# A change to a kernel

A Trainium2 kernel in raw Bass. Each change is traced through the code before it is run; then its result is given, and at the end why.

## The inputs

From the reference program:

~~~python
D_MODEL = 1024
BATCH = 1
SEQ = 512
DEPTH = 2
CTX_LEN = 256
GRID_W = 64
N_EVEN = (DEPTH + 1) // 2
N_ODD = DEPTH // 2
N_MOD = 6
EPS = 1e-6
MIX_WIDTH = D_MODEL
FOURIER_WIDTH = MIX_WIDTH // 2
FOURIER_GROUPS = 4
FOURIER_GROUP_DIM = FOURIER_WIDTH // FOURIER_GROUPS
GLA_HEADS = 4
GLA_VAL_WIDTH = MIX_WIDTH - FOURIER_WIDTH
GLA_DV = GLA_VAL_WIDTH // GLA_HEADS
GLA_DK = GLA_DV // 2
GLA_KEY_WIDTH = GLA_HEADS * GLA_DK
GLA_GATE_RANK = 16
GLA_GATE_TEMP = 16.0
GLA_CHUNK = 64
EVEN_SPLITS = [FOURIER_WIDTH,
               FOURIER_WIDTH + GLA_KEY_WIDTH,
               FOURIER_WIDTH + 2 * GLA_KEY_WIDTH,
               FOURIER_WIDTH + 2 * GLA_KEY_WIDTH + GLA_VAL_WIDTH,
               FOURIER_WIDTH + 2 * GLA_KEY_WIDTH + 2 * GLA_VAL_WIDTH]
EVEN_IN_WIDTH = EVEN_SPLITS[-1] + GLA_GATE_RANK
HEAD_DIM = 128
ATT_HEADS = D_MODEL // HEAD_DIM
ATT_KV_HEADS = 2
ATT_GROUP = ATT_HEADS // ATT_KV_HEADS
Q_WIDTH = ATT_HEADS * HEAD_DIM
Q_BLOCK = 128
CONV_W = 3
def setup_inputs(seed=0):
    out = dict(first_inputs(seed))
    for name, value in second_inputs(seed + 1).items():
        if name != "x":
            out[name + "_2"] = value
    return out
def setup_inputs(seed=0):
    import zlib
    import numpy as np
    out = dict(_drawn_inputs(seed))
    spreads = {}
    factors = {'g_gla_out': 2.735,
     'g_q': 7.678,
     'g_k': 8.0,
     'rw_lnx_g_2': 3.693,
     'rw_lnx_b_2': 5.011,
     'hg_lb_logits_2': 2.741,
     'hg_norm_g_2': 3.788}
    for name, (base, spread) in spreads.items():
        noise = np.random.default_rng([zlib.crc32(name.encode()), seed]).standard_normal(out[name].shape)
        drawn = base * np.exp(spread * noise) if base else spread * noise
        out[name] = jnp.asarray(drawn.astype(out[name].dtype))
    for name, factor in factors.items():
        out[name] = (out[name] * factor).astype(out[name].dtype)
    return out
~~~

## The kernel

This version passes the check below. Parts that the changes do not touch are left out, as marked.

~~~python
from contextlib import ExitStack
from math import exp
import concourse.bass as bass
from concourse import mybir
F32 = mybir.dt.float32
I32 = mybir.dt.int32
ALU = mybir.AluOpType
ACT = mybir.ActivationFunctionType
AX = mybir.AxisListType
MUL, ADD, SUB = ALU.mult, ALU.add, ALU.subtract
P = 128
D = 1024
KD = D // P
LAT, CTX = 512, 256
T = LAT + CTX
# ... lines 16 to 19 left out
KF = DFF // P
# ... lines 21 to 23 left out
NE = 64
# ... lines 25 to 32 left out
COL = {}
# ... lines 34 to 38 left out
OFF = {}
# ... lines 40 to 42 left out
    OFF[_name] = _at
    _at += _n
BIG = _at
BIG_N = 25600
STAT_N = 5500
STAT = BIG + BIG_N
ARENA = STAT + STAT_N
def stage(nc, name, names, early=None):
    st = ExitStack()
    sems = {n: nc.alloc_semaphore(f"{name}_{n}") for n in names.split()}
    sems.update(early or {})
    st.callback(nc.all_engine_barrier)
    st.callback(lambda: nc.clear_and_free_semaphores(list(sems.values())))
    return st, sems
class Count:
    def __init__(self, eng, sem, base=0):
        self.eng, self.sem, self.base, self.n = eng, sem, base, 0
    def done(self, ins):
        ins.then_inc(self.sem, 1)
        self.n += 1
        return ins
    def wait(self):
        self.eng.wait_ge(self.sem, self.base + self.n)
    def link(self, ins):
        self.done(ins)
        self.wait()
def kernel_program(nc, io):
    top = ExitStack()
    with top:
        ar = top.enter_context(nc.sbuf_tensor("arena", [P, ARENA], F32))
        ps = top.enter_context(nc.psum_tensor("psum", [P, 8, 512], F32))
        def at(off, *dims):
            n = 1
            for d in dims:
                n *= d
            v = ar[:, off:off + n]
            if len(dims) == 2:
                v = v.rearrange("p (a b) -> p a b", a=dims[0])
            if len(dims) == 3:
                v = v.rearrange("p (a b c) -> p a b c", a=dims[0], b=dims[1])
            return v
# ... lines 84 to 93 left out
        H = m["at"](BIG, KF, T)
# ... lines 95 to 102 left out
        up = Feed(nc, "up0", io["w_ffn_up"][0], KD)
# ... lines 104 to 113 left out
        up = Feed(nc, "up1", io["w_ffn_up"][1], KD)
        project(nc, m, "ato", ato, m["A"], [LAT] * KD, residual(m, LAT, 1, 2), squares=LAT, then=up)
        down = Feed(nc, "dn1", io["w_ffn_down"][1], KF)
        ffn_up(nc, m, 1, LAT, up, Norm(m, LAT, 3, (1, 3)), down)
        rwp = Feed(nc, "rwp", io["w_in_2"][0:15], KD)
        ctx = {"ctx": nc.alloc_semaphore("ctx2")}
        project(nc, m, "dn1", down, H, [LAT] * KD, residual(m, LAT, 1, 5), squares=LAT, then=rwp,
# ... lines 121 to 123 left out
        project(nc, m, "rwp", rwp, m["A"], sizes, rwkv_in(m, sizes), norm=Norm(m, T, 4, (2, 0)))
        gates, masks = {"gw": nc.alloc_semaphore("rw_gw")}, {"mk": nc.alloc_semaphore("rw_mk")}
        rwkv_keys(nc, m, lambda sp: load_rwkv_gates(sp, m, io, {**gates, **masks}))
        rwkv_gates(nc, m, io, gates)
        rwkv_scan(nc, m, io, masks)
        hgp = Feed(nc, "hgp", io["w_in_2"][15:35], KD)
        rwkv_out(nc, m, io, hgp)
# ... lines 131 to 137 stand in the diff
        project(nc, m, "out", out, m["A"], [LAT] * KD, residual(m, LAT, 2, 2), squares=LAT,
                also=lambda sp: router_tables(sp, m, io, early))
        norm_only(nc, m, "n7", Norm(m, LAT, 5, (2, 3)))
        router(nc, m, io, early)
        experts(nc, m, io)
        final_norm(nc, m, "n8", COL["gfin_2"], io=io)
MOD_PASS = 2048
MOD_PASSES = MT * P // MOD_PASS
def modulations(nc, m, io, then):
    NS = 3
    KH = KD // 2
    NP = 3 * MOD_PASSES
    CH = 2 * NP
    st, s = stage(nc, "mod", "const x zero sc mm rows tr ev own sq ss " + " ".join(f"w{u}" for u in range(NS)))
    slots = m["at"](BIG, NS, KH, MOD_PASS)
    cols, ps, mod, gsc, ident = m["cols"], m["ps"], m["mod"], m["gsc"], m["ident"]
# ... lines 154 to 156 left out
    with st, nc.Block() as block:
        @block.sync
        def _(sp):
            sp.dma_start(cols, io["cols"]).then_inc(s["const"], 16)
            for n in range(CH):
                u = n % NS
                if n >= NS:
                    sp.wait_ge(s["mm"], n - NS + 1)
                sp.dma_start(slots[:, u, :, :].rearrange("p k n -> p (k n)"),
                             io["w_mod_r"][n * P:(n + 1) * P, :]).then_inc(s[f"w{u}"], 16)
            then.begin(m, sp)
# ... lines 168 to 183 left out
        def _(act):
            act.wait_ge(s["const"], 16)
            act.wait_ge(s["zero"], 1)
            cv = cols[:, COL["c"]:COL["c"] + 4 * KD].rearrange("p (g v k) -> p g k v", g=2, v=2)
            act.activation(silu_c[:, 0, :, 0:2], cv[:, 0, :, :], ACT.Silu)
            act.activation(silu_c[:, 1, :, 0:2], cv[:, 1, :, :], ACT.Silu).then_inc(s["sc"], 1)
            for n in range(NP):
                act.wait_ge(s["mm"], 2 * n + 2)
                if n >= 2:
                    act.wait_ge(s["tr"], n - 1)
                act.activation(rows[:, n % 2, :], ps[:, n % 2, :], ACT.Copy).then_inc(s["rows"], 1)
        @block.tensor
        def _(pe):
            def turn(n):
# ... lines 198 to 203 left out
                t.then_inc(s["tr"], 1)
            pe.wait_ge(s["sc"], 1)
# ... lines 206 to 224 left out
        def _(dve):
# ... lines 226 to 232 left out
            for n in range(NP):
                l, t = n // MOD_PASSES, n % MOD_PASSES
                dve.wait_ge(s["tr"], n + 1)
# ... lines 236 to 280 left out
class Norm:
# ... lines 282 to 285 left out
        self.rstd = m["misc"][:, RSTD:RSTD + self.tiles]
# ... lines 287 to 294 left out
    def act(self, act, s):
# ... lines 296 to 299 left out
            act.activation(self.root[:, 0:self.tiles], m["ps"][:, 6, 0:self.tiles], ACT.Sqrt, scale=1.0 / D,
                           bias=m["misc"][:, 0:1]).then_inc(s["nrt"], 1)
        for k in range(KD):
            act.wait_ge(s["nxn"], k + 1)
            for j, a, b in [(0, 0, LAT)] + ([(1, LAT, T)] if self.n == T else []):
                o = act.activation(m["A"][:, k, a:b], self.xn[:, k % 2, a:b], ACT.Identity,
                                   scale=m["gsc"][:, self.gsc, j * KD + k:j * KD + k + 1],
# ... lines 307 to 320 left out
        mm = pe.matmul(m["ps"][:, 6, t:t + 1], ss[:, t * P:(t + 1) * P], m["ones"][:, 0:1], start=True, stop=True)
# ... lines 322 to 324 left out
        mm = pe.matmul(m["ps"][:, 6 + t // 4, t % 4 * P:(t % 4 + 1) * P], rstd[:, t:t + 1].to_broadcast([P, P]), m["ident"],
                       start=True, stop=True)
    mm.then_inc(s["nbc"], 1)
def project(nc, m, name, feed, src, sizes, evac, norm=None, squares=None, then=None, also=None):
    st, s = stage(nc, name, Norm.SEMS + "mm act dve own sq ss", feed.sems)
    ps, kt, N = m["ps"], feed.kt, feed.n
# ... lines 331 to 334 left out
        def _(sp):
            feed.rest(m, sp, s["mm"])
            if also is not None:
                also(sp)
            if then is not None:
                then.behind(m, sp, feed, s["mm"])
# ... lines 341 to 396 left out
def residual(m, n, layer, which):
    def evac(t):
        def run(dve, s, b):
            for j, a, e in ([(0, 0, LAT), (1, LAT, T)] if n == T else [(0, 0, LAT)]):
                x = m["X"][:, t, a:e]
                g = m["mod"][:, layer, j, which * KD + t:which * KD + t + 1]
                ins = dve.scalar_tensor_tensor(x, m["ps"][:, 2 * b + j, 0:e - a], g, x, MUL, ADD)
# ... lines 404 to 406 left out
def ffn_up(nc, m, layer, n, feed, norm, then):
    N = 2 * KF
    st, s = stage(nc, f"up{layer}", Norm.SEMS + "mm cv tp own sl hv", feed.sems)
    ps, A, cols, at = m["ps"], m["A"], m["cols"], m["at"]
    H = at(BIG, KF, T)
# ... lines 412 to 419 left out
        def _(sp):
            feed.rest(m, sp, s["mm"])
            then.behind(m, sp, feed, s["mm"])
# ... lines 423 to 475 left out
    st, s = stage(nc, name, Norm.SEMS)
    with st, nc.Block() as block:
        @block.tensor
        def _(pe):
            norm.pe(pe, s)
        @block.scalar
        def _(act):
            norm.act(act, s)
        @block.vector
        def _(dve):
            norm.dve(dve, s)
def final_norm(nc, m, name, gain, ctx=None, io=None):
    st, s = stage(nc, name, "nsum nrt nrs nbc x sq ss cx cs y", ctx)
    X, ps, misc, at = m["X"], m["ps"], m["misc"], m["at"]
    ss, sq, root = at(NRM_SS, T), at(NRM_SQ, 2, T), at(NRM_RT, 8)
    rstd = misc[:, RSTD:RSTD + 4]
    bank = 6 if io is None else 0
    with st, nc.Block() as block:
        @block.sync
        def _(sp):
            if io is not None:
                for k in range(KD):
                    sp.wait_ge(s["x"], k + 1)
                    sp.dma_start(io["out"][k * P:(k + 1) * P, :], X[:, k, 0:LAT]).then_inc(s["y"], 16)
                sp.wait_ge(s["y"], 16 * KD)
        @block.tensor
        def _(pe):
            if io is None:
                sums_to_tokens(pe, m, s, 4)
            pe.wait_ge(s["nrs"], 1)
            roots_to_columns(pe, m, s, rstd, 4)
# ... lines 507 to 552 left out
EV_CUM = EV_Z + T
EV_TMP = EV_CUM + 4 * T
def fourier(nc, m, io):
    st, s = stage(nc, "fft", "tab g gc o oc")
    at, ps, A = m["at"], m["ps"], m["A"]
# ... lines 558 to 560 left out
    cc, sc = at(o + 8 * LAT, 2, CTX), at(o + 8 * LAT + 2 * CTX, 2, CTX)
    f = at(o + 8 * LAT + 4 * CTX, 2 * P)
    G = at(o + 8 * LAT + 4 * CTX + 2 * P, TT, 2 * P)
    with st, nc.Block() as block:
        @block.sync
        def _(sp):
            sp.dma_start(f, io["dft128"]).then_inc(s["tab"], 16)
            for dst, src in ((cl, "cos_lat"), (sl, "sin_lat"), (cc, "cos_ctx"), (sc, "sin_ctx")):
                sp.dma_start(dst, io[src].rearrange("(k p) n -> p k n", p=P)).then_inc(s["tab"], 16)
# ... lines 570 to 591 left out
        def _(act):
            for g in range(4):
                act.wait_ge(s["g"], g + 1)
                if g:
                    act.wait_ge(s["o"], g)
                act.activation(G.rearrange("p t c -> p (t c)"),
                               ps[:, 0:3, :].rearrange("p a c -> p (a c)"), ACT.Copy).then_inc(s["gc"], 1)
        @block.vector
        def _(dve):
            for g in range(4):
                b = 3 + 2 * (g % 2)
                dve.wait_ge(s["o"], g + 1)
                dve.tensor_copy(A[:, g, :], ps[:, b:b + 2, :].rearrange("p a c -> p (a c)")[:, 0:T]
                                ).then_inc(s["oc"], 1)
def gla_gates(nc, m, io):
    st, s = stage(nc, "glg", "w pre a own")
    at, ps, cols = m["at"], m["ps"], m["cols"]
    wg = at(OFF["W"], 2, 256)
    z = at(EV_Z, T)
    cum = at(EV_CUM, 4, T)
    t1, t2 = at(OFF["W"] + 512, T), at(OFF["W"] + 512 + T, T)
    with st, nc.Block() as block:
        @block.sync
        def _(sp):
            sp.dma_start(wg[0:16, :, :], io["w_gla_gate"].rearrange("d r n -> r d n")).then_inc(s["w"], 16)
        @block.tensor
        def _(pe):
            pe.wait_ge(s["w"], 16)
            for n in range(4):
                lhsT = wg[0:16, n // 2, (n % 2) * P:(n % 2 + 1) * P]
                pe.matmul(ps[:, 2 * n, :], lhsT, z[0:16, 0:LAT], start=True, stop=True)
                pe.matmul(ps[:, 2 * n + 1, 0:CTX], lhsT, z[0:16, LAT:T], start=True, stop=True).then_inc(s["pre"], 1)
        @block.scalar
        def _(act):
            a = Count(act, s["a"])
            for n in range(4):
                b = cols[:, COL["bgate"] + n:COL["bgate"] + n + 1]
                act.wait_ge(s["pre"], n + 1)
                if n:
                    act.wait_ge(s["own"], 3 * n)
                a.link(act.activation(t1, pair_banks(ps, n, T), ACT.Abs, bias=b))
                a.link(act.activation(t1, t1, ACT.Exp, scale=-1.0))
                a.link(act.activation(t1, t1, ACT.Ln, bias=m["misc"][:, 3:4]))
        @block.vector
        def _(dve):
            own = Count(dve, s["own"])
            for n in range(4):
                b = cols[:, COL["bgate"] + n:COL["bgate"] + n + 1]
                dve.wait_ge(s["a"], 3 * n + 1)
                own.link(dve.tensor_scalar(t2, pair_banks(ps, n, T), b, 0.0, ADD, ALU.min))
                dve.wait_ge(s["a"], 3 * n + 3)
                own.link(dve.tensor_tensor(t2, t2, t1, SUB))
                own.link(running_sum(dve, m["rst128"], t2, cum[:, n, :], n // 2))
def running_sum(dve, reset, src, dst, backward):
    if backward:
        return dve.tensor_tensor_scan(dst[:, ::-1], reset, src[:, ::-1], 0.0, MUL, ADD)
    return dve.tensor_tensor_scan(dst, reset, src, 0.0, MUL, ADD)
ROUNDS = [(0, 2, 1, 4, 0), (2, 4, 1, 0, 0), (6, 6, -1, 5, 1)]
HG_IN = BIG
HG_CUM = BIG + 20 * T
# ... lines 652 to 659 stand in the diff
    return m["at"](off, n, T)[:, :, bass.ds(col, w)]
def gated_scan(nc, m, name, cfg, io):
    st, s = stage(nc, name, "tab ref exps vb hat tr trc sc sm o0 o1 zs0 zs1 upd0 upd1 z0 z1 oev own init qc er fown")
    at, ps = m["at"], m["ps"]
    NP, C, sc_, NC = cfg["pairs"], cfg["C"], cfg["scale"], P // cfg["C"]
    ZW = 512 // NP
    o = cfg["base"]
    bufs = {}
    for n, w in (("mu", P), ("ml", P), ("pref", NC * NP), ("dl", NC * NP), ("nref", NC * NP), ("erl", 2 * NC * NP),
                 ("elp", NP), ("st", 8 * P if NP == 4 else 4 * P), ("ep", NP * P), ("en", NP * P)):
        bufs[n], o = o, o + w
    w0 = OFF["W"]
# ... lines 672 to 674 left out
    masks = [at(bufs["mu"], P).bitcast(I32), at(bufs["ml"], P).bitcast(I32)]
# ... lines 676 to 680 left out
    ep, en, qh, kh = (at(bufs[n], NP, P) for n in ("ep", "en", "qh", "kh"))
# ... lines 682 to 687 left out
    chunks = [list(range(NC)), list(range(NC))[::-1]]
    lastcol = [C - 1, 0]
    def rounds(e, body, before=None):
        for j, (first, count, step, t0, d) in enumerate(ROUNDS):
# ... lines 692 to 702 left out
    def after(e, sem, count):
        if not isinstance(count, int) or count:
            e.wait_ge(s[sem], count)
    with st, nc.Block() as block:
        @block.sync
        def _(sp):
            for j in range(2):
                sp.dma_start(masks[j], io["masks"][cfg["masks"][j]]).then_inc(s["tab"], 16)
            sp.dma_start(bm, io["blockmask"][:, 0:ZW] if NP == 4 else io["blockmask2"]).then_inc(s["tab"], 16)
        def pe_body(pe, n, col, d, nxt):
# ... lines 713 to 716 left out
            pe.wait_ge(s["hat"], n + 1)
            for p in range(NP):
                mm = pe.transpose(ps[:, 0, p * P:(p + 1) * P], kh[:, p, :], m["ident"])
            mm.then_inc(s["tr"], 1)
# ... lines 721 to 725 left out
            mm.then_inc(s["sc"], 1)
            pe.wait_ge(s["sm"], n + 1)
            pe.wait_ge(s["trc"], n + 1)
# ... lines 729 to 760 left out
        def act_front(act, n, col, d):
            after(act, "tr", n)
            act.activation(vb, tiles_at(m, cfg["v"], 4, col), ACT.Copy).then_inc(s["vb"], 1)
            act.wait_ge(s["ref"], n + 1)
# ... lines 765 to 767 left out
            cum = at(cfg["cum"][d], NP * T)
# ... lines 769 to 785 left out
        def dve_refs(dve, n, col, d):
            own = Count(dve, s["fown"], n)
            after(dve, "exps", n)
            cum = cfg["cum"][d]
# ... lines 790 to 806 left out
        def dve_body(dve, n, col, d, nxt):
# ... lines 808 to 832 left out
            dst = tiles_at(m, cfg["o"], 4, col)
# ... lines 834 to 841 left out
        def _(pe):
            rounds(pe, pe_body)
        @block.scalar
        def _(act):
            act_front(act, *first_round)
            rounds(act, act_body)
# ... lines 848 to 863 left out
def gla_out(nc, m, then):
    st, s = stage(nc, "glo", "sq mm rt rs sr a b fin own")
    at, ps = m["at"], m["ps"]
    O = at(OFF["A"] + 4 * T, 4, T)
# ... lines 868 to 872 left out
    ps = m["ps"]
    with st, nc.Block() as block:
        @block.sync
        def _(sp):
            then.begin(m, sp)
# ... lines 878 to 894 left out
        def _(pe):
            for h in range(heads):
                b = 2 * (h % 2)
                pe.wait_ge(s["sq"], h + 1)
                if h >= 2:
                    pe.wait_ge(s["rt"], h - 1)
                mm = pe.matmul(ps[:, b, :], ones, sq[:, h % 2, 0:LAT], start=True, stop=True)
                if n == T:
                    mm = pe.matmul(ps[:, b + 1, 0:CTX], ones, sq[:, h % 2, LAT:T], start=True, stop=True)
                mm.then_inc(s["mm"], 1)
        @block.vector
        def _(dve):
            own = Count(dve, s["own"])
            for h in range(heads):
                dve.wait_ge(s["rt"], h + 1)
                x = rs[:, h % 2, 0:n]
                own.link(dve.reciprocal(x, x))
                own.link(dve.tensor_tensor(O[:, h, 0:n], O[:, h, 0:n], x, MUL))
                dve.wait_ge(s["sr"], h + 1)
                dve.scalar_tensor_tensor(O[:, h, 0:n], O[:, h, 0:n], gain(h), r[:, h, 0:n], MUL, MUL
                                         ).then_inc(s["fin"], 1)
def qk_norm_rope(nc, m, io):
    st, s = stage(nc, "qkn", "tab sq mm rt g rot own fin vt")
    at, ps, cols = m["at"], m["ps"], m["cols"]
    qkv = at(BIG, 12, T)
    flat = at(BIG, 12 * T)
    W = OFF["W"]
# ... lines 922 to 924 left out
    def after(e, sem, count):
        if not isinstance(count, int) or count:
            e.wait_ge(s[sem], count)
    with st, nc.Block() as block:
        @block.sync
        def _(sp):
            sp.dma_start(cos, io["rope_cos"]).then_inc(s["tab"], 16)
            sp.dma_start(sin, io["rope_sin"]).then_inc(s["tab"], 16)
            sp.dma_start(perm, io["swap_halves"]).then_inc(s["tab"], 16)
# ... lines 934 to 951 left out
        def _(pe):
            pe.wait_ge(s["tab"], 16 * 3)
            for first, count, h0, off, w in segments:
                def sums(i):
                    pe.wait_ge(s["sq"], i + (first + 1))
                    after(pe, "rt", i + first)
                    pe.matmul(ps[:, 0, 0:w], m["ones"], sq[:, 0:w], start=True, stop=True).then_inc(s["mm"], 1)
# ... lines 959 to 1000 left out
def attention(nc, m, io, then):
    st, s = stage(nc, "att", "sco mx nm ex rs pn tr ptc pv oe")
    at, ps = m["at"], m["ps"]
# ... lines 1004 to 1008 left out
    sm, o = at(o, 3, 4), o + 12
    scale = float(P) ** -0.5
    N = 32
    with st, nc.Block() as block:
        @block.sync
        def _(sp):
            then.begin(m, sp)
        @block.tensor
        def _(pe):
            def scores(g):
                if g >= 2:
                    pe.wait_ge(s["ex"], g - 1)
                b = 2 * (g % 2)
                lhsT, k = qkv[:, g // 4, g % 4 * P:(g % 4 + 1) * P], qkv[:, 8 + g // 16, :]
                pe.matmul(ps[:, b, :], lhsT, k[:, 0:LAT], start=True, stop=True)
                pe.matmul(ps[:, b + 1, 0:CTX], lhsT, k[:, LAT:T], start=True, stop=True).then_inc(s["sco"], 1)
# ... lines 1025 to 1048 left out
        def _(act):
# ... lines 1050 to 1055 left out
            def done(n):
                act.wait_ge(s["pv"], 4 * n + 4)
                act.activation(m["A"][:, n, 0:LAT], ps[:, 6 + n % 2, :], ACT.Copy).then_inc(s["oe"], 1)
# ... lines 1059 to 1092 left out
RW_R, RW_K, RW_V = BIG, BIG + 4 * T, BIG + 8 * T
RW_WD, RW_AD, RW_GD = BIG + 12 * T, BIG + 13 * T, BIG + 14 * T
RW_T1, RW_KK = BIG + 15 * T, BIG + 16 * T
RW_A_HAT = (BIG + 20 * T, OFF["A"] + 4 * T)
RW_R_HAT = (BIG + 24 * T, OFF["W"])
RW_B_HAT = (BIG + 28 * T, BIG + 32 * T)
RW_K_HAT = (OFF["A"], BIG + 36 * T)
RW_BON = OFF["W"] + 4 * T
RW_LAST = RW_BON + 4 * LAT
RW_C = 64
RW_NC = T // RW_C
RW_Y = RW_KK
RW_SCRATCH = [(RW_R, 8 * T), (RW_WD, 2 * T), (RW_T1, T), (RW_Y + 4 * LAT, 4 * T - 4 * LAT)]
def rwkv_in(m, sizes):
    cols, ps = m["cols"], m["ps"]
# ... lines 1108 to 1138 left out
def rwkv_keys(nc, m, loads):
    st, s = stage(nc, "rwk", "t sq mm rt own fin")
    at, ps, cols = m["at"], m["ps"], m["cols"]
    k, kk = at(RW_K, 4, T), at(RW_KK, 4, T)
    sq, rs = at(OFF["W"], 2, T), at(OFF["W"] + 2 * T, 2, T)
    with st, nc.Block() as block:
        @block.sync
        def _(sp):
            loads(sp)
        @block.vector
        def _(dve):
            own = Count(dve, s["own"])
            for p in range(4):
                c = cols[:, COL["k_k"] + p:COL["k_k"] + p + 1]
                dve.tensor_scalar(kk[:, p, :], k[:, p, :], c, None, MUL).then_inc(s["t"], 1)
            for p in range(4):
# ... lines 1155 to 1158 left out
                dve.tensor_tensor(kk[:, p, :], kk[:, p, :], x, MUL).then_inc(s["fin"], 1)
        @block.scalar
        def _(act):
# ... lines 1162 to 1164 left out
            def square(p):
# ... lines 1166 to 1168 left out
                act.activation(sq[:, p % 2, :], kk[:, p, :], ACT.Square).then_inc(s["sq"], 1)
# ... lines 1170 to 1178 left out
        def _(pe):
            for p in range(4):
                b = 2 * (p % 2)
                pe.wait_ge(s["sq"], p + 1)
                if p >= 2:
                    pe.wait_ge(s["rt"], p - 1)
                pe.matmul(ps[:, b, :], m["bones"], sq[:, p % 2, 0:LAT], start=True, stop=True)
                pe.matmul(ps[:, b + 1, 0:CTX], m["bones"], sq[:, p % 2, LAT:T], start=True, stop=True
                          ).then_inc(s["mm"], 1)
def rwkv_gates(nc, m, io, early):
    st, s = stage(nc, "rwg", "pw pa sw sa cu ex t1 ka ea ep en own", early)
    at, ps, cols = m["at"], m["ps"], m["cols"]
    w2, a2 = rwkv_gate_weights(m)
    wd, ad = at(RW_WD, T), at(RW_AD, T)
    r, k, kk = at(RW_R, 4, T), at(RW_K, 4, T), at(RW_KK, 4, T)
    last = at(RW_LAST, 2, 4, RW_NC)
    bon = at(RW_BON, 4, LAT)
    N = 8
    def hat(which, n):
        return at(which[n % 2] + n // 2 * T, T)
    with st, nc.Block() as block:
# ... lines 1200 to 1212 left out
        def _(act):
            def gates(n):
# ... lines 1215 to 1217 left out
                act.activation(hat(RW_A_HAT, n), pair_banks(ps, 0, T), ACT.Sigmoid, bias=cols[:, c:c + 1]).then_inc(s["sw"], 1)
                act.wait_ge(s["pa"], n + 1)
                c = COL["a0"] + 4 * d + p
                act.activation(hat(RW_R_HAT, n), pair_banks(ps, 1, T), ACT.Sigmoid, bias=cols[:, c:c + 1]).then_inc(s["sa"], 1)
            def exps(n):
                d, p = n % 2, n // 2
                a, cum = hat(RW_A_HAT, n), hat(RW_K_HAT, n)
                act.wait_ge(s["ex"], n + 1)
                act.activation(a, a, ACT.Exp, scale=-TAU).then_inc(s["ea"], 1)
                ends = cum.rearrange("p (a c) -> p a c", c=RW_C)[:, :, RW_C - 1 if d == 0 else 0]
                act.activation(last[:, d, p, :], ends, ACT.Exp, scale=-TAU)
                act.wait_ge(s["t1"], n + 1)
                act.wait_ge(s["ka"], n + 1)
                act.activation(hat(RW_R_HAT, n)[:, 0:LAT], cum[:, 0:LAT], ACT.Exp, scale=-TAU).then_inc(s["ep"], 1)
                act.wait_ge(s["ep"], n + 1)
                act.activation(cum, cum, ACT.Exp, scale=TAU).then_inc(s["en"], 1)
            for n in range(0, N, 2):
                gates(n)
# ... lines 1236 to 1258 stand in the diff
            t1 = [at(RW_T1, T), None]
            def front(n):
                d, p = n % 2, n // 2
                ka, rk = (cols[:, COL[c] + p:COL[c] + p + 1] for c in ("k_a", "r_k"))
                dve.wait_ge(s["sw"], n + 1)
# ... lines 1264 to 1269 stand in the diff
                    dve.wait_ge(s["t1"], n + 1)
                    own.link(dve.scalar_tensor_tensor(t, t, 1.0, k[:, p, :], ADD, MUL))
                else:
                    t, z = k[:, p, :], bon[:, p, :]
                    t1[1] = t
                    dve.wait_ge(s["ka"], n + 1)
                    own.link(dve.tensor_scalar(x, x, -1.0, ka, ADD, MUL))
                    dve.scalar_tensor_tensor(t, x, 1.0, t, ADD, MUL).then_inc(s["t1"], 1)
                    dve.wait_ge(s["t1"], n + 1)
                    own.link(dve.tensor_tensor(z, t[:, 0:LAT], t1[0][:, 0:LAT], ADD))
                    dve.scalar_tensor_tensor(z, z, rk, r[:, p, 0:LAT], MUL, MUL)
            def back(n):
                a, b, e = hat(RW_A_HAT, n), hat(RW_B_HAT, n), hat(RW_K_HAT, n)
                dve.wait_ge(s["ea"], n + 1)
                dve.scalar_tensor_tensor(a, kk[:, n // 2, :], -1.0, a, MUL, MUL)
# ... lines 1285 to 1290 stand in the diff
                back(n)
                back(n + 1)
def rwkv_gate_weights(m):
    return m["at"](RW_K_HAT[1] + 3 * T, 4 * P), m["at"](RW_B_HAT[1] + 3 * T, 4 * P)
def load_rwkv_gates(sp, m, io, sems):
    w2, a2 = rwkv_gate_weights(m)
    sp.dma_start(w2, io["rw_w2_2"].rearrange("d r n -> (d r) n")).then_inc(sems["gw"], 16)
    sp.dma_start(a2, io["rw_a2_2"].rearrange("d r n -> (d r) n")).then_inc(sems["gw"], 16)
    sp.dma_start(m["at"](RW_MASKS, 2, 6 * RW_C), io["rw_masks"]).then_inc(sems["mk"], 16)
    sp.dma_start(m["at"](RW_EYE, RW_C), io["rw_eye"]).then_inc(sems["mk"], 16)
RW_MASKS = OFF["rst128"]
RW_EYE = RW_LAST + 2 * 4 * RW_NC
RW_PREFETCH = 3
RW_SEMS = ("sq q2 w wc sk ak r1 R1 q4 q4c u1 u1c rb rbm r2 R2 q8 q8c xh xc t w2 u2 uc g R4 r3 R3 pq pm em r0 v vc bk bc "
           "y zt yc z init")
def rwkv_scan(nc, m, io, early):
    st, s = stage(nc, "rws", RW_SEMS, early)
    at, ps = m["at"], m["ps"]
    regions = [list(x) for x in RW_SCRATCH]
    C = RW_C
    W4 = 4 * C
# ... lines 1312 to 1330 left out
    Q2, P4, Q4, R16, R32, Wb, U, zt = (four() for _ in range(8))
    Q8 = Q2
    masks, eye = at(RW_MASKS, 2, 3, 2 * C), at(RW_EYE, C)
    last = at(RW_LAST, 2, 4, RW_NC)
    Y = at(RW_Y, 4, LAT)
    ident = m["ident"]
    N = 2 * RW_NC
    order = [[8, 9, 10, 11, 0, 1, 2, 3, 4, 5, 6, 7], [11, 10, 9, 8, 7, 6, 5, 4, 3, 2, 1, 0]]
    H = [slice(0, 64), slice(64, 128)]
    def item(j):
        d, i = j % 2, j // 2
        return d, order[d][i], i >= 4
    def hat(which, j, p, h):
        d, c, _ = item(j)
        return at(which[d] + p * T + c * C, C)[H[h], :]
    def a_and_r(j, p, h):
        d, c, emit = item(j)
        step = RW_R_HAT[d] - RW_A_HAT[d]
        return at(RW_A_HAT[d], 2, step)[H[h], 0:2 if emit else 1, p * T + c * C:p * T + (c + 1) * C]
    def bank(b, half=None):
        if half is None:
            return ps[:, b, :]
        return ps[:, b, half * W4:(half + 1) * W4].rearrange("p (a c) -> p a c", a=4)
    def out(b, h, p, half=0):
        return ps[H[h], b, half * W4 + p * C:half * W4 + (p + 1) * C]
    def each(step):
        for p in range(4):
            for h in range(2):
                mm = step(p, h)
        return mm
# ... lines 1361 to 1364 left out
    with st, nc.Block() as block:
        @block.tensor
        def _(pe):
            def after(sem, count):
                if count > 0:
                    pe.wait_ge(s[sem], count)
# ... lines 1371 to 1477 left out
            def fifth(r):
# ... lines 1479 to 1485 left out
                if active(r - 2):
                    j = r - 2
                    d, _, emit = item(j)
# ... lines 1489 to 1516 left out
            def after(sem, count):
                if count > 0:
                    act.wait_ge(s[sem], count)
# ... lines 1520 to 1561 left out
        def _(dve):
            def after(sem, count):
                if count > 0:
                    dve.wait_ge(s[sem], count)
# ... lines 1566 to 1569 left out
            def scores(r):
# ... lines 1571 to 1581 left out
            for d in range(2):
                dve.memset(z[d], 0.0).then_inc(s["init"], 1)
            dve.wait_ge(s["mk"], 32)
            for r in range(-1, N + 2):
                if active(r - 1):
                    j = r - 1
                    d, _, emit = item(j)
                    after("sk", r)
                    after("y", j - 1)
                    if emit:
                        dve.tensor_tensor(AR[j % 2].rearrange("p a b c -> p a (b c)"),
                                          ps[:, 1, :].rearrange("p (a c) -> p a c", a=4),
                                          repeat(masks[:, d, 2, :], 4), MUL).then_inc(s["ak"], 1)
                    else:
                        dve.tensor_tensor(AR[j % 2][:, :, 0, :],
                                          ps[:, 1, :].rearrange("p (a b c) -> p a b c", a=4, b=2)[:, :, 0, :],
                                          repeat(masks[:, d, 2, 0:C], 4), MUL).then_inc(s["ak"], 1)
# ... lines 1599 to 1604 left out
                if active(r - 1) and item(r - 1)[2]:
                    j = r - 1
                    after("rb", j - 7)
                    dve.tensor_tensor(RB[j % 2], bank(2, 0), repeat(masks[:, j % 2, 2, C:2 * C], 4), MUL).then_inc(s["rbm"], 1)
# ... lines 1609 to 1630 left out
                if active(r - 2):
                    j = r - 2
                    d, c, emit = item(j)
                    after("y", j + 1)
                    after("z", j - 1)
                    add(zt, 1, z[d]).then_inc(s["zt"], 1)
                    if emit:
                        dst = Y[:, :, c * C:(c + 1) * C]
                        if j < 16:
                            dve.tensor_scalar(dst, bank(1, 1), 1.0, None, MUL).then_inc(s["yc"], 1)
                        else:
                            add(dst, 1, dst, 1).then_inc(s["yc"], 1)
                    after("zt", j + 1)
                    end = last[:, d, :, c:c + 1].to_broadcast([P, 4, C])
                    dve.tensor_tensor(z[d], zt, end, MUL).then_inc(s["z"], 1)
def rwkv_out(nc, m, io, then):
    st, s = stage(nc, "rwo", "w mm1 mm2 mm3 mm4 yc sq rt own fin")
    at, ps, cols = m["at"], m["ps"], m["cols"]
# ... lines 1649 to 1651 left out
    y, bon, v, gd, done = at(RW_Y, 4, LAT), at(RW_BON, 4, LAT), at(RW_V, 4, T), at(RW_GD, LAT), at(HG_Y, 4, T)
    bones = m["bones"]
    with st, nc.Block() as block:
        @block.sync
        def _(sp):
            sp.dma_start(g2, io["rw_g2_2"]).then_inc(s["w"], 16)
            then.begin(m, sp, RW_PREFETCH)
# ... lines 1659 to 1671 left out
        def _(act):
            for p in range(4):
                act.wait_ge(s["yc"], p + 1)
                if p:
                    act.wait_ge(s["mm2"], p)
                act.activation(sq, y[:, p, :], ACT.Square).then_inc(s["sq"], 1)
                act.wait_ge(s["mm2"], p + 1)
                if p:
                    act.wait_ge(s["fin"], p)
                act.activation(rs, ps[:, 3, :], ACT.Sqrt, scale=1.0 / 64, bias=m["misc"][:, 1:2]).then_inc(s["rt"], 1)
        @block.vector
        def _(dve):
            own = Count(dve, s["own"])
            for p in range(4):
# ... lines 1686 to 1689 left out
                dve.wait_ge(s["mm3"], p + 1)
                if p:
                    dve.wait_ge(s["fin"], p)
                own.done(dve.tensor_tensor(t1, ps[:, 1, :], v[:, p, 0:LAT], MUL))
                dve.wait_ge(s["rt"], p + 1)
                own.link(dve.reciprocal(rs, rs))
                own.link(dve.tensor_tensor(yp, yp, rs, MUL))
# ... lines 1697 to 1711 stand in the diff
            pool.tensor_copy(m["A"][:, 0:4, 0:LAT], at(HG_Y, 4, T)[:, :, 0:LAT])
        @block.scalar
        def _(act):
            act.wait_ge(s["d"], 1)
            act.activation(lb, df, ACT.Sigmoid)
            act.activation(lb1, df, ACT.Sigmoid, scale=-1.0).then_inc(s["lb"], 1)
            for n in range(8):
                act.activation(cum[:, n, :], f[:, n, :], ACT.Sigmoid).then_inc(s["sg"], 1)
                act.wait_ge(s["sg"], 2 * n + 1)
# ... lines 1721 to 1741 stand in the diff
    head_norm(nc, m, st, s, 4, LAT, m["bones"], 64, at(OFF["A"] + 4 * T, 4, T), at(HG_IN + 16 * T, 4, T),
              at(HG_CUM, 2, T), at(HG_CUM + 2 * T, 2, T), lambda h: m["cols"][:, COL["hgn"]:COL["hgn"] + 1], then)
ROWS = LAT + P
EW = 4096 + 2048
RT_TABLE = STAT
RT_ETAB = RT_TABLE + 4 * NE * 2
RT_END = RT_ETAB + 4 * P + 8
SH_EARLY = 2
SH_W = BIG + 2 * EW
RT_RW = BIG
# ... lines 1752 to 1757 left out
def router_tables(sp, m, io, sems):
    at = m["at"]
    sp.dma_start(at(RT_RW, KD, NE), io["router_w_2"].rearrange("(k p) n -> p k n", p=P)).then_inc(sems["w"], 16)
    sp.dma_start(at(RT_RB, NE), io["router_b_2"].to_broadcast([P, NE])).then_inc(sems["w"], 16)
# ... lines 1762 to 1766 left out
def router(nc, m, io, early):
    st, s = stage(nc, "rou", "mm sg own gt tt tc row0 row1 st pos cnt eb ebr z gu si up hd ht htc dn yc shy", early)
    at, ps, A = m["at"], m["ps"], m["A"]
    wgu, wdn = at(SH_W, KD, 2, 256), at(SH_W + 4096, 2, D)
    rw, rb, lower = at(RT_RW, KD, NE), at(RT_RB, NE), at(RT_LOWER, NE)
    before, qnum, iota = at(RT_BEFORE, P), at(RT_QNUM, 2, 5), at(RT_IOTA, P)
    o = RT_FREE
    sc, o = at(o, 4, NE), o + 4 * NE
# ... lines 1775 to 1803 left out
    sg, o = at(o, 256), o + 256
# ... lines 1805 to 1818 left out
    with st, nc.Block() as block:
# ... lines 1820 to 1837 left out
        def _(pe):
# ... lines 1839 to 1852 left out
            for t in range(SH_EARLY):
                if t:
                    pe.wait_ge(s["up"], t)
# ... lines 1856 to 1915 left out
        def _(pool):
            pool.memset(zero, 0.0).then_inc(s["z"], 1)
            for t in range(SH_EARLY):
                pool.wait_ge(s["si"], t + 1)
                pool.wait_ge(s["up"], t + 1)
                if t:
                    pool.wait_ge(s["ht"], t)
                pool.tensor_tensor(hid, sg, su, MUL).then_inc(s["hd"], 1)
        @block.vector
        def _(dve):
# ... lines 1926 to 1980 left out
            for c in range(4):
                back, end = (1, 2) if c < 2 else (0, 3)
# ... lines 1983 to 2017 left out
def experts(nc, m, io):
    NS = 3
    SH = LAT // P - SH_EARLY
    st, s = stage(nc, "moe", "tab wa0 wa1 wa2 wb0 wb1 wb2 wc0 wc1 wc2 gu si hd ht htc dns use yc0 yc1 oh im ix own "
                  "ga0 ga1 ga2 tr trc sc0 sc1 sc2 shy pw all va ids fl0 fl1 fl2 fl3 fs ft fx xz x sq ss")
    at, ps, A, X = m["at"], m["ps"], m["A"], m["X"]
# ... lines 2024 to 2042 left out
    sg, o = at(o, 256), o + 256
# ... lines 2044 to 2065 left out
    def over(e, sub, before=None):
# ... lines 2067 to 2117 left out
                pool.tensor_tensor(m["misc"][:, 31:32], m["misc"][:, 2:3], m["misc"][:, 2:3], ADD).then_inc(s["pw"], 1)
# ... lines 2119 to 2151 left out
            pool.tensor_tensor(m["misc"][:, 30:31], m["misc"][:, 2:3], m["misc"][:, 2:3], ADD).then_inc(s["all"], 1)
# ... lines 2153 to 2314 left out
def shape_constants():
# ... lines 2316 to 2324 left out
    f["rst64"] = np.tile(np.arange(T) % 64 != 0, (P, 1))
# ... lines 2326 to 2363 left out
def kernel(**inputs):
# ... lines 2365 to 2382 left out
    for name, count in COLS:
# ... lines 2384 to 2409 left out
    floats, masks = shape_constants()
# ... lines 2411 to 2414 left out
    io = {k: nc.dram_tensor(k + "_in", v.shape, mybir.dt.from_np(v.dtype), kind="ExternalInput").ap()
          for k, v in arrays.items()}
# ... lines 2417 to 2423 left out
~~~

## The check

Each version is built for the chip and then run in the instruction-level simulator with its race detector on. The run must end, and the outputs must be finite and agree with the reference within bounds. A version can fail by a data race, a semaphore race, a deadlock, NaN or inf, wrong values, a read of memory that it has not written, or a refusal by the build. The simulator fills memory that was never written with NaN and refuses most reads of bytes that still belong to an earlier tile.

## Change 1, to the kernel above

~~~diff
--- before.py
+++ after.py
@@ -131,7 +131,7 @@
         sizes = [LAT] * 4 + [T] * 12 + [LAT] * 4
         project(nc, m, "hgp", hgp, m["A"], sizes, copy_out(m, big, sizes), norm=Norm(m, T, 4, (2, 0), kept=True))
         hgrn_gates(nc, m, io)
-        gated_scan(nc, m, "hgs", HGRN, io)
+        hgrn_scan(nc, m)
         out = Feed(nc, "out", io["w_out_2"], KD)
         hgrn_out(nc, m, io, out)
         early = {n: nc.alloc_semaphore("rou_" + n) for n in ("w", "wsg", "wsd")}
@@ -652,8 +652,6 @@
 HG_Y = BIG + 28 * T
 GLA = dict(pairs=2, C=128, scale=1.0 / 16, q=BIG + 4 * T, k=(BIG + 6 * T, BIG + 6 * T), v=BIG + 12 * T,
            cum=(EV_CUM, EV_CUM + 2 * T), masks=("incl_u", "incl_l"), base=EV_TMP, o=OFF["A"] + 4 * T)
-HGRN = dict(pairs=4, C=64, scale=1.0, q=BIG, k=(BIG + 4 * T, BIG + 8 * T), v=BIG + 12 * T,
-            cum=(HG_CUM, HG_CUM + 4 * T), masks=("incl64_u", "incl64_l"), base=STAT, o=OFF["A"] + 4 * T)
 def repeat(v, n):
     return v.rearrange("p (a c) -> p a c", a=1).to_broadcast([v.shape[0], n, v.shape[1]])
 def tiles_at(m, off, n, col, w=P):
@@ -1236,23 +1234,6 @@
                 gates(n + 1)
                 exps(n)
                 exps(n + 1)
-        @block.gpsimd
-        def _(pool):
-            def front(n):
-                a, aa = hat(RW_A_HAT, n), hat(RW_R_HAT, n)
-                pool.wait_ge(s["cu"], n + 1)
-                pool.tensor_tensor(a, hat(RW_K_HAT, n), a, SUB).then_inc(s["ex"], 1)
-                pool.wait_ge(s["sa"], n + 1)
-                pool.tensor_tensor(hat(RW_B_HAT, n), aa, kk[:, n // 2, :], MUL).then_inc(s["ka"], 1)
-            def back(n):
-                rh = hat(RW_R_HAT, n)[:, 0:LAT]
-                pool.wait_ge(s["ep"], n + 1)
-                pool.tensor_tensor(rh, rh, r[:, n // 2, 0:LAT], MUL)
-            for n in range(0, N, 2):
-                front(n)
-                front(n + 1)
-                back(n)
-                back(n + 1)
         @block.vector
         def _(dve):
             own = Count(dve, s["own"])
@@ -1264,6 +1245,9 @@
                 running_sum(dve, m["rst64"], hat(RW_A_HAT, n), hat(RW_K_HAT, n), d).then_inc(s["cu"], 1)
                 dve.wait_ge(s["sa"], n + 1)
                 x = hat(RW_R_HAT, n)
+                dve.tensor_tensor(hat(RW_B_HAT, n), x, kk[:, p, :], MUL).then_inc(s["ka"], 1)
+                dve.wait_ge(s["cu"], n + 1)
+                dve.tensor_tensor(hat(RW_A_HAT, n), hat(RW_K_HAT, n), hat(RW_A_HAT, n), SUB).then_inc(s["ex"], 1)
                 if d == 0:
                     t = t1[0]
                     dve.tensor_scalar(t, x, -1.0, ka, ADD, MUL).then_inc(s["t1"], 1)
@@ -1285,6 +1269,9 @@
                 dve.wait_ge(s["en"], n + 1)
                 own.link(dve.tensor_tensor(b, b, e, MUL))
                 dve.tensor_tensor(e, e, t1[n % 2], MUL)
+                rh = hat(RW_R_HAT, n)[:, 0:LAT]
+                dve.wait_ge(s["ep"], n + 1)
+                dve.tensor_tensor(rh, rh, r[:, n // 2, 0:LAT], MUL)
             for n in range(0, N, 2):
                 front(n)
                 front(n + 1)
@@ -1697,15 +1684,24 @@
                 own.link(dve.tensor_scalar(yp, yp, gg, bb, MUL, ADD))
                 own.link(dve.tensor_tensor(yp, yp, t1, ADD))
                 dve.tensor_tensor(done[:, p, 0:LAT], ps[:, 2, :], yp, MUL).then_inc(s["fin"], 1)
+HG_Q_HAT = (OFF["W"], OFF["W"] + 4 * LAT)
+HG_STEP = STAT
+HG_SCRATCH = HG_STEP + 8 * RW_NC
 def hgrn_gates(nc, m, io):
-    st, s = stage(nc, "hgg", "d lb sg ln own")
+    st, s = stage(nc, "hgg", "d lb sg ln cu mid ep en own g")
     at, cols = m["at"], m["cols"]
-    q = at(HG_IN, 4 * T)
+    q = at(HG_IN, 4, T)
     f, cum = at(HG_IN + 4 * T, 8, T), at(HG_CUM, 8, T)
-    W = OFF["W"]
-    lf = at(W, 2, T)
-    df, lb, lb1 = at(W + 2 * T, 8), at(W + 2 * T + 8, 8), at(W + 2 * T + 16, 8)
+    step = at(HG_STEP, 8, RW_NC)
+    o = HG_SCRATCH
+    lf, ref, fall = at(o, 2, T), at(o + 2 * T, 8, RW_NC), at(o + 2 * T + 8 * RW_NC, 8, RW_NC)
+    o += 2 * T + 16 * RW_NC
+    df, lb, lb1 = at(o, 8), at(o + 8, 8), at(o + 16, 8)
     lg = cols[:, COL["lb"]:COL["lb"] + 16].rearrange("p (d e k) -> p e d k", d=2, e=2)
+    def q_hat(n):
+        return at(HG_Q_HAT[n // 4], 4, LAT)[:, n % 4, :]
+    def chunks(n):
+        return cum[:, n, :].rearrange("p (a c) -> p a c", c=RW_C)
     with st, nc.Block() as block:
         @block.gpsimd
         def _(pool):
@@ -1721,21 +1717,166 @@
                 act.activation(f[:, n, :], f[:, n, :], ACT.Sigmoid, scale=-1.0).then_inc(s["sg"], 1)
             act.wait_ge(s["lb"], 1)
             act.wait_ge(s["sg"], 16)
-            act.activation(q, q, ACT.Silu)
+            act.activation(q[:, :, 0:LAT], q[:, :, 0:LAT], ACT.Silu)
             for n in range(8):
                 if n >= 2:
-                    act.wait_ge(s["own"], n - 1)
+                    act.wait_ge(s["cu"], n - 1)
                 act.activation(lf[:, n % 2, :], cum[:, n, :], ACT.Ln, scale=lb1[:, n:n + 1], bias=lb[:, n:n + 1]
                                ).then_inc(s["ln"], 1)
+            for n in range(8):
+                act.wait_ge(s["mid"], n + 1)
+                act.activation(q_hat(n), cum[:, n, 0:LAT], ACT.Exp).then_inc(s["ep"], 1)
+                act.wait_ge(s["ep"], n + 1)
+                act.activation(cum[:, n, :], cum[:, n, :], ACT.Exp, scale=-1.0).then_inc(s["en"], 1)
+            act.wait_ge(s["g"], 1)
+            act.activation(step, step, ACT.Exp)
         @block.vector
         def _(dve):
+            own = Count(dve, s["own"])
             dve.tensor_tensor(df.rearrange("p (d k) -> p d k", d=2), lg[:, 0, :, :], lg[:, 1, :, :], SUB
                               ).then_inc(s["d"], 1)
-            own = Count(dve, s["own"])
+            def centre(n):
+                last = RW_C - 1 if n < 4 else 0
+                dve.wait_ge(s["cu"], n + 1)
+                x = chunks(n)
+                own.link(dve.tensor_scalar(ref[:, n, :], x[:, :, RW_C // 2], 1.0, None, MUL))
+                own.link(dve.tensor_tensor(fall[:, n, :], x[:, :, last], ref[:, n, :], SUB))
+                dve.tensor_tensor(x, x, ref[:, n, :].rearrange("p (a c) -> p a c", c=1).to_broadcast([P, RW_NC, RW_C]), SUB
+                                  ).then_inc(s["mid"], 1)
             for n in range(8):
                 dve.wait_ge(s["ln"], n + 1)
-                own.done(running_sum(dve, m["rst64"], lf[:, n % 2, :], cum[:, n, :], n // 4))
-                dve.tensor_scalar(f[:, n, :], f[:, n, :], lb1[:, n:n + 1], None, MUL)
+                running_sum(dve, m["rst64"], lf[:, n % 2, :], cum[:, n, :], n // 4).then_inc(s["cu"], 1)
+                if n:
+                    centre(n - 1)
+            centre(7)
+            e = RW_NC - 1
+            own.done(dve.tensor_tensor(step[:, 0:4, 0:e], fall[:, 0:4, 0:e], ref[:, 0:4, 1:e + 1], ADD))
+            own.done(dve.tensor_tensor(step[:, 0:4, e:e + 1], fall[:, 0:4, e:e + 1], ref[:, 0:4, 0:1], ADD))
+            own.done(dve.tensor_tensor(step[:, 4:8, 1:e + 1], fall[:, 4:8, 1:e + 1], ref[:, 4:8, 0:e], ADD))
+            own.link(dve.memset(step[:, 4:8, 0:1], 0.0))
+            dve.memset(m["misc"][:, 31:32], 0.0).then_inc(s["g"], 1)
+            for n in range(8):
+                dve.wait_ge(s["ep"], n + 1)
+                dve.scalar_tensor_tensor(q_hat(n), q[:, n % 4, 0:LAT], 64.0 ** -0.5, q_hat(n), MUL, MUL)
+                dve.wait_ge(s["en"], n + 1)
+                dve.scalar_tensor_tensor(cum[:, n, :], f[:, n, :], lb1[:, n:n + 1], cum[:, n, :], MUL, MUL)
+def hgrn_scan(nc, m):
+    st, s = stage(nc, "hgs", "sc sm tr trc up o oe zt z init")
+    at, ps = m["at"], m["ps"]
+    C = RW_C
+    W4 = 4 * C
+    o = HG_SCRATCH
+    S = [at(o + u * W4, 4, C) for u in range(2)]
+    kvT = [at(o + 2 * W4 + u * 2 * W4, 2, 4, C) for u in range(2)]
+    z = [at(o + 6 * W4 + d * W4, 4, C) for d in range(2)]
+    zt = [at(o + (8 + d) * W4, 4, C) for d in range(2)]
+    step = at(HG_STEP, 2, 4, RW_NC)
+    masks = at(RW_MASKS, 2, 6, C)
+    O, v = at(OFF["A"] + 4 * T, 4, T), at(HG_IN + 12 * T, 4, T)
+    ident = m["ident"]
+    N = 2 * RW_NC
+    order = [[8, 9, 10, 11, 0, 1, 2, 3, 4, 5, 6, 7], [11, 10, 9, 8, 7, 6, 5, 4, 3, 2, 1, 0]]
+    H = [slice(0, 64), slice(64, 128)]
+    def item(j):
+        d, i = j % 2, j // 2
+        return d, order[d][i], i >= 4
+    def k_hat(j, p, h):
+        d, c, _ = item(j)
+        return at(HG_CUM + (4 * d + p) * T + c * C, C)[H[h], :]
+    def q_hat(j, p, h):
+        d, c, _ = item(j)
+        return at(HG_Q_HAT[d] + p * LAT + c * C, C)[H[h], :]
+    def bank(b):
+        return ps[:, b, 0:W4].rearrange("p (a c) -> p a c", a=4)
+    def out(b, h, p, half=0):
+        return ps[H[h], b, half * W4 + p * C:half * W4 + (p + 1) * C]
+    def each(step):
+        for p in range(4):
+            for h in range(2):
+                mm = step(p, h)
+        return mm
+    with st, nc.Block() as block:
+        @block.tensor
+        def _(pe):
+            def after(sem, count):
+                if count > 0:
+                    pe.wait_ge(s[sem], count)
+            def ahead(j):
+                u = j % 2
+                _, c, emit = item(j)
+                after("trc", j - 1)
+                each(lambda p, h: pe.matmul(out(2 + u, h, p), k_hat(j, p, h), ident[H[h], H[h]], start=True, stop=True))
+                each(lambda p, h: pe.matmul(out(2 + u, h, p, 1), v[H[h], p, c * C:(c + 1) * C], ident[H[h], H[h]],
+                                            start=True, stop=True)).then_inc(s["tr"], 1)
+                if emit:
+                    after("sm", j - 9)
+                    each(lambda p, h: pe.matmul(out(u, h, p), k_hat(j, p, h), q_hat(j, p, h), start=True, stop=True)
+                         ).then_inc(s["sc"], 1)
+            def sums(j):
+                u = j % 2
+                d, _, emit = item(j)
+                after("trc", j + 1)
+                after("zt", j - 1)
+                each(lambda p, h: pe.matmul(out(4 + u, h, p), kvT[u][H[h], 0, p, :], kvT[u][H[h], 1, p, :],
+                                            start=True, stop=True)).then_inc(s["up"], 1)
+                if emit:
+                    after("sm", j - 7)
+                    after("z", j - 1)
+                    after("oe", j - 9)
+                    for p in range(4):
+                        for h in range(2):
+                            pe.matmul(out(6 + u, h, p), z[d][H[h], p, :], q_hat(j, p, h), start=True, stop=False)
+                        for h in range(2):
+                            mm = pe.matmul(out(6 + u, h, p), kvT[u][H[h], 1, p, :], S[u][H[h], p, :], start=False, stop=True)
+                    mm.then_inc(s["o"], 1)
+            ahead(0)
+            for j in range(N):
+                if j + 1 < N:
+                    ahead(j + 1)
+                sums(j)
+        @block.scalar
+        def _(act):
+            for j in range(N):
+                act.wait_ge(s["tr"], j + 1)
+                if j >= 2:
+                    act.wait_ge(s["up"], j - 1)
+                if j >= 10:
+                    act.wait_ge(s["o"], j - 9)
+                act.activation(kvT[j % 2].rearrange("p a b c -> p (a b c)"), ps[:, 2 + j % 2, :], ACT.Copy).then_inc(s["trc"], 1)
+        @block.vector
+        def _(dve):
+            def after(sem, count):
+                if count > 0:
+                    dve.wait_ge(s[sem], count)
+            def scores(j):
+                if item(j)[2]:
+                    after("sc", j - 7)
+                    after("o", j - 9)
+                    dve.tensor_tensor(S[j % 2], bank(j % 2), repeat(masks[:, j % 2, 5, :], 4), MUL).then_inc(s["sm"], 1)
+            def state(j):
+                u = j % 2
+                d, c, emit = item(j)
+                after("up", j + 1)
+                after("z", j - 1)
+                dve.tensor_tensor(zt[d], bank(4 + u), z[d], ADD).then_inc(s["zt"], 1)
+                if emit:
+                    after("o", j - 7)
+                    dst = O[:, :, c * C:(c + 1) * C]
+                    if j < 16:
+                        dve.tensor_scalar(dst, bank(6 + u), 1.0, None, MUL).then_inc(s["oe"], 1)
+                    else:
+                        after("oe", j - 8)
+                        dve.tensor_tensor(dst, bank(6 + u), dst, ADD).then_inc(s["oe"], 1)
+                after("zt", j + 1)
+                dve.tensor_tensor(z[d], zt[d], step[:, d, :, c:c + 1].to_broadcast([P, 4, C]), MUL).then_inc(s["z"], 1)
+            for d in range(2):
+                dve.memset(z[d], 0.0).then_inc(s["init"], 1)
+            dve.wait_ge(s["init"], 2)
+            scores(0)
+            for j in range(N):
+                if j + 1 < N:
+                    scores(j + 1)
+                state(j)
 def hgrn_out(nc, m, io, then):
     st, s = stage(nc, "hgo", "sq mm rt rs sr a b fin own")
     at = m["at"]
~~~

### Trace

1. The hunks in order.
 - Call site: `gated_scan(... HGRN ...)` becomes `hgrn_scan(nc, m)`.
 - Constants: `HGRN` is deleted.
 - `rwkv_gates`: the gpsimd block goes. Its three operations move to the vector block: B_HAT (`ka`), cum minus A_HAT (`ex`) and the `rh` product.
 - `hgrn_gates`: scratch moves to STAT, q_hat goes to W, and there are new semaphores cu, mid, ep, en, g, plus `ref`, `fall`, `step`.
 - New `hgrn_scan`: all 8 banks, 24 items, semaphores sc sm tr trc up o oe zt z init.

2. `rwkv_gates`, front. After `running_sum(...)` (cu) and `wait sa n+1`, the vector engine writes B_HAT(n), waits `cu` n+1, then writes A_HAT(n) = K − A. Could the in-place update of x for d=1 overtake the B_HAT read? The retained `dve.wait_ge(s["ka"], n + 1)` stands before it. For d=0, ACT overwrites R_HAT only after both `t1` and `ka`. Exp on A waits `ex`; exp on cum follows that in ACT's own FIFO, so the K read is complete.

3. The gate weights lie in tile 3 of K_HAT[1] and B_HAT[1]. At n=7 B_HAT is written after sa=8, hence after the last `pa`, as the deleted block required.

4. `rwkv_gates`, back. `b*e` reads B_HAT, written by the same engine. The Trainium skill says Vector program order does not make a read-after-write safe. Here `wait en n+1` follows ACT's `wait ka n+1`, so it is ordered by semaphore. `rh` waits `ep` n+1. Fronts 0 and 1 need only sw/sa (and their own increments), and ACT then runs exps 0 and 1, so no cycle arises. All increments of ka and ex have one source.

5. `hgrn_gates`, space. STAT has 5500 columns. The gates use 96 + 1536 + 192 + 24 = 1848. The scan uses 96 + 10·256 = 2656. q_hat needs 4096 columns of W, while the RWKV layout puts data there to at least 4·768 + 2048 + 96 + 64 = 5280. HG_CUM ends at BIG+28T, where HG_Y starts. None that are in use together overlap.

6. `hgrn_gates`, ACT. Ln n writes lf[n%2] after `cu` ≥ n−1, so scans 0..n−2 are finished. Trips: n=2 waits 1, n=7 waits 6. Silu of q has no increment, yet vector reads q after `ep`. Is that ordered? The skill calls ScalarE strict FIFO, and `ep` belongs to a later activation of that engine. The passing `silu_c` pair is consumed the same way through its second increment. f is safe too: Exp comes after `sg` ≥ 16.

7. `centre(n)`: waits cu n+1, writes ref (linked), fall (linked), then x − ref (mid). Then ACT writes q_hat(n) from cum (ep), waits ep, and exponentiates cum in place (en). The vector products wait ep and en. The second hop uses f·lb1·exp(−(cum−ref)), replacing the removed f·lb1. q is used only in 0:LAT, which matches `sizes = [LAT] * 4 + ...`.

8. `step`. Forward order is 8,9,10,11,0..7. With z = exp(ref_c)·S_in, the next z is (z + ΣkV)·exp(fall_c + ref_next). For c=11 the line uses `ref[:, 0:4, 0:1]`; for c=7 the result is never used. Backward, c takes ref[c−1], and c=0 gets 0. All 96 columns are written; the link waits own for all four writes and the following memset raises g. `misc` 31 is column 31, written again in `experts` and read by no printed line. The algebra holds.

9. `hgrn_scan`, operands. k_hat and v transposes are matmuls against `ident[H,H]`, K=64 rows of half h into partitions of half h. up = lhsT k^T[time,k], rhs v^T[time,v] → [k,v], the layout of z. o = z^T q + (v^T)^T S → [v,time]. S[tk,tq] takes mask index 5, the same columns as `masks[:, d, 2, C:2C]` in `rwkv_scan`. Who fills it? `load_rwkv_gates` into `RW_MASKS`; no printed stage between writes there. The `rwkv_out` buffer addresses (lines 1649-1651) are left out, so that much is unseen.

10. Accumulation flags in bank 6+u. For each p: h0 start, h1 start, h0 stop, h1 stop. By the skill a first matmul clears the bank for the quadrants written. h0 covers quadrants 0-1 and h1 2-3, and group p is complete before p+1 starts. No open sum loses its bits.

11. Semaphores, PE side. j=0: transposes to bank 2, tr=1. j=8 is the first emit: sc=1 in bank 0; the sm wait is −1, skipped. j=10: `after("sm", 1)` covers item 8, which last used bank 0. sums(10): trc≥11, zt≥9 (item 8 read bank 4), sm≥3, z≥9 (state 8), oe≥1 (item 8 left bank 6). j=23: trc 24, zt 22, sm 16, z 22, oe 14. zt, z and oe, and the sm wait in ahead, each cover the item two back; trc and sm in sums cover the item itself.

12. ACT and vector side. ACT for j reuses kvT[u] after up≥j−1 and, from 10 on, o≥j−9, both item j−2. scores(j) waits sc j−7 and o j−9. state(j) waits up j+1, z j−1 and, if emitting, o j−7. Therefore z[d] is rewritten only after PE read it. ACT, PE and vector touch no bank together: banks 2/3 by trc, 0/1 by sm, 4/5 by zt, 6/7 by oe.

13. O. j=8..15 writes chunks 0..3 (d=0) and 7..4 (d=1). j=16 adds to chunk 4, last written by j=15; `after("oe", j - 8)` = 8 covers it. j=23 adds to chunk 0. Eight chunks, two contributions each.

14. Deadlock? Vector runs scores(j+1) before state(j), needing ahead(j+1), which PE issues before sums(j). ahead(j+1) needs trc j and sm of item j−1, both behind sums and states no later than j−2 or j−3. At j=9: ahead(10) needs sm 1 (scores(8)), which needs only ahead(8). No cycle.

15. Range. Masking is now by multiplication, where `gated_scan` used integer masks. An infinite product above the diagonal would give NaN. q_hat(0)·k_hat(63) is about exp of the whole decay of a chunk, so about 88 nats over 63 steps, a mean of 1.4 per step, would be needed. For unit-spread gate inputs the mean of −ln σ is about 0.8, and the lower bound lb reduces it further. That comes to about 51. The weights' spread is not printed, so this stays possible but not shown.

16. Weighing. Every synchronisation and index question closed. The riskiest new access is the z[d] rewrite against the PE read, closed by `after("o", j - 7)` before the multiply. What remains is the multiplicative mask under extreme decay, and the unseen addresses in `rwkv_out`. Forecast: the version passes.

Verdict before the run: it passes the check (chance of passing: 75 in 100).

### Result

The version passed the check. It also gave the right result on a Trainium2 chip.

## Why change 1 passed

A near version failed with a data race:

~~~text
RaceCondition: Single-core race (core 0)
READ(arena) without proper synchronization with prior op WRITE(arena) which is DVE instruction #1535, but this READ is only synchronized with DVE instructions through #1534.
Prior Instruction I-18196 : DVE TensorScalarPtr wait:S[hgs_o]>=8 out=[dt.float32@arena_set+12579:[[52127, 128], [768, 4], [1, 64]]] in=[dt.float32@psum_set+3584:[[4096, 128], [1, 256]], 1] op0=AluOpType.mult reverse0=False op1=AluOpType.bypass reverse1=False apply_transpose=False is_tensor_scalar_addr=False is_scalar_tensor_tensor=False is_tensor_tensor_scan=False negate_second_output=False  update:S[hgs_oe]++1
[cut]
~~~

From that version to this one:

~~~diff
--- before.py
+++ after.py
@@ -1866,4 +1866,5 @@
                         dve.tensor_scalar(dst, bank(6 + u), 1.0, None, MUL).then_inc(s["oe"], 1)
                     else:
+                        after("oe", j - 8)
                         dve.tensor_tensor(dst, bank(6 + u), dst, ADD).then_inc(s["oe"], 1)
                 after("zt", j + 1)
~~~

The easiest place to break was the accumulation into `O`. Item 15 (backward, i=7) stores chunk 4 with `tensor_scalar`. Item 16 (forward, i=8) reads chunk 4 back as `dst` and adds to it. Both run on the vector engine.

In this version `after("oe", j - 8)` waits for 8 at j=16. Items 8 to 15 raise `oe` exactly eight times, so the store of item 15 is complete. At j=23 it waits for 15, which covers items 8 to 22.

The near version lacks only that line. Its message names a TensorScalarPtr with `S[hgs_o]>=8`. `after("o", j - 7)` gives 8 only at j=15, so this is item 15's store. The reader is not printed; it is likely item 16's add. The waits there on `up`, `z` and `o` do not cover the store, and the earlier `after("zt", j + 1)` at j=15 reaches only the `zt` add before it, likely #1534.

The deciding rule comes from the message: a same-engine read needs synchronization that covers the write, a wait or an explicit drain. The Trainium skill also says the pipeline drain does not make such a read safe, though it reports that one intervening vector operation removed the stale read. Three stand between here, so harm on a chip is unlikely; not run.

The trace in hindsight. Step 13 decided the case: it put item 15's store and item 16's add on chunk 4 and closed the pair with `after("oe", j - 8)` = 8, the line whose absence fails in the near version. Step 16 ranked the z[d] rewrite as riskier; that access is also ordered, by `after("o", j - 7)`.

Step 15 rested on a guessed spread of the gate inputs; the result settles that the multiplied mask meets no overflow on the tested inputs. Step 9 left the `rwkv_out` addresses unseen; correct values make an overwrite of the masks unlikely. Step 6's unsignalled Silu was accepted by the race detector.

To carry over. When a new vector-engine loop stores a tile in one trip and adds to it in place in a later trip, find the first trip that reads back and check that a wait or an explicit drain covers the exact store it reads, even on the same engine.
